# A change to a kernel

A Trainium2 kernel in raw Bass. Each change is traced through the code before it is run; then its result is given, and at the end why.

## The inputs

From the reference program:

~~~python
D_MODEL = 1024
BATCH = 1
SEQ = 256
DEPTH = 1
HEAD_DIM = 64
DSA_GROUPS = ((128, 1), (512, 4), (2048, 16))
DSA_HEADS_PER_GROUP = 4
DSA_HEADS = DSA_HEADS_PER_GROUP * len(DSA_GROUPS)
MOBA_HEADS = 8
MOBA_BLOCK = 256
MOBA_TOPK = 3
MOBA_Q_CHUNK = 64
D_FF = ((8 * D_MODEL // 3 + 127) // 128) * 128
DSA_WIDTH = DSA_HEADS * HEAD_DIM
MOBA_WIDTH = MOBA_HEADS * HEAD_DIM
DSA_OUT = DSA_HEADS_PER_GROUP * HEAD_DIM
IN_WIDTH = 3 * DSA_WIDTH + 3 * MOBA_WIDTH + 2 * D_MODEL
EPS = 1e-6
NEG = -1e30
f32 = jnp.float32
DEPTH_2 = 2
N_Q_A = 16
N_KV_A = 2
GROUP_A = N_Q_A // N_KV_A
WINDOW = 128
BLOCK = 128
N_H_B = 16
ROT_DIM = HEAD_DIM // 4
ROPE_THETA = 500000.0
D_FF_2 = -(-8 * D_MODEL // (3 * 256)) * 256
N_MIXERS = 2
N_A = (DEPTH_2 + 1) // 2
N_B = DEPTH_2 // 2
QKV_A = (N_Q_A + 2 * N_KV_A) * HEAD_DIM
QKV_B = 3 * N_H_B * HEAD_DIM
_drawn_inputs = setup_inputs
def setup_inputs(seed=0):
    out = dict(first_inputs(seed))
    for name, value in second_inputs(seed + 1).items():
        if name != "x":
            out[name + "_2"] = value
    return out
def setup_inputs(seed=0):
    import zlib
    import numpy as np
    out = dict(_drawn_inputs(seed))
    spreads = {}
    factors = {'norm_ffn1': 5.695,
     'norm_mix': 6.612,
     'norm_ffn2': 7.26,
     'norm_final': 2.768,
     'ada_b_2': 3.764,
     'norm1_g_2': 4.204,
     'q_norm_a_2': 8.0,
     'k_norm_a_2': 8.0,
     'sinks_a_2': 32.297,
     'norm2_g_2': 6.08}
    for name, (base, spread) in spreads.items():
        noise = np.random.default_rng([zlib.crc32(name.encode()), seed]).standard_normal(out[name].shape)
        drawn = base * np.exp(spread * noise) if base else spread * noise
        out[name] = __import__('jax').numpy.asarray(drawn.astype(out[name].dtype))
    for name, factor in factors.items():
        out[name] = (out[name] * factor).astype(out[name].dtype)
    return out
~~~

## The kernel

This version passes the check below. Parts that the changes do not touch are left out, as marked.

~~~python
from contextlib import ExitStack
import numpy as np
import concourse.bass as bass
from concourse import mybir
P = 128
S = 256
D = 1024
KD = D // P
FF = 2816
KF = FF // P
HD = 64
EPS = 1e-6
CH = 8
CW = CH * P
RAW = 6
RING = 7
# ... lines 17 to 38 left out
def ffn_order(n):
    outs = [(f"{w}{n}", f) for f in range(KF) for w in ("gate", "up")]
    return by_output(outs, KD, 4, 1 if n else KD)
def down_order(n):
    return by_output([(f"down{n}", m) for m in range(KD)], KF, 4, 2)
# ... lines 44 to 60 left out
STAGES = (("ffn0", ffn_order(0)), ("down0", down_order(0)), ("mix1", mix1_order()), ("up", up_order()),
          ("wout", by_output([("wout", m) for m in range(KD)], KD, 4, 1)),
          ("ffn1", ffn_order(1)), ("down1", down_order(1)), ("mix2", by_output(MIX2_OUTS, KD, 3, 1)), ("wo2", heads_order("wo2")),
          ("ffn2", ffn_order(2)), ("down2", down_order(2)), ("mix3", by_output(MIX3_OUTS, KD, 3, 1)), ("wo3", heads_order("wo3")),
          ("ffn3", ffn_order(3)), ("down3", down_order(3)))
TILES = [t for _, order in STAGES for t in order]
NW = len(TILES) // CH
assert len(TILES) % CH == 0
C0, _n = {}, 0
for _name, _order in STAGES:
    C0[_name] = _n // CH
    assert _n % CH == 0
    _n += len(_order)
# ... lines 74 to 79 stand in the diff
MARKS |= set(range(CH - 1, len(TILES), CH))
_rank = {i: n + 1 for n, i in enumerate(sorted(MARKS))}
for _o, _i in LAST.items():
    END[_o] = _rank[_i + 1 if _o[0] in PAIRED and _o[1] % 2 == 0 else _i]
CHUNK_END = [_rank[c * CH + CH - 1] for c in range(NW)]
NA = 2 * 6 * KD
# ... lines 86 to 107 left out
def constants():
# ... lines 109 to 127 left out
    half = HD // 8
    freq = np.power(np.float32(500000.0), -np.arange(half, dtype=np.float32) * np.float32(2.0) / np.float32(16))
    d = np.arange(P) % HD
    put("invf", np.where(d < 16, freq[d % half], 0.0))
# ... lines 132 to 135 left out
class Tally:
    def __init__(self, sem):
        self.sem, self.n = sem, 0
    def mark(self, step):
        step.then_inc(self.sem, 1)
        self.n += 1
SQUARES = [2 if s == 3 else 1 for s in range(7)]
# ... lines 143 to 146 left out
SCALED1 = {o: n + 1 for n, o in enumerate(o for o in MIX1_OUTS if o[0] not in PAIRED)}
VALUED1 = {o: n + 1 for n, o in enumerate(o for o in MIX1_OUTS if o[0] in PAIRED)}
# ... lines 149 to 159 left out
RES = ("down0", "wout", "down1", "wo2", "down2", "wo3", "down3")
def two_blocks(nc: bass.Bass, x_in, stream, ada, con_in, c_in, pos_in, out):
    with ExitStack() as ctx:
        def sb(name, shape, dt=F32, scope=ctx):
            return scope.enter_context(nc.sbuf_tensor(name, shape, dt))
# ... lines 165 to 177 stand in the diff
        gmod = sb("gmod", [P, 2, 2, KD])
        gfin = sb("gfin", [P, KD])
        shift = sb("shift", [P, 2, 2, KD, 2])
        Rb = sb("Rb", [P, S])
        Rf = sb("Rf", [P, S])
        ss = sb("ss", [P, 2, S])
        sq = sb("sq", [P, 2, 2, S])
        tiny = sb("tiny", [P, 64])
        rtok = sb("rtok", [P, 2])
        dg = sb("dg", [P, 2, S])
# ... lines 188 to 195 stand in the diff
            bcol = sb("bcol", [P, 3, 2], F32, scope)
            pos = sb("pos", [P, S], mybir.dt.int32, scope)
# ... lines 198 to 212 stand in the diff
            st1 = sb("st1", [P, 2, 12], F32, scope)
        with ExitStack() as scope:
            kT2 = sb("kT2", [P, S], F32, scope)
            kt2 = sb("kt2", [P, 5, S], F32, scope)
            vt2 = sb("vt2", [P, 2, S], F32, scope)
            v2 = sb("v2", [P, 2, P], F32, scope)
            q2 = sb("q2", [P, KD, S], F32, scope)
# ... lines 220 to 227 stand in the diff
            nsink = sb("nsink", [P, 16], F32, scope)
            dgk = sb("dgk", [P, 2, S], F32, scope)
        with ExitStack() as scope:
            k3 = sb("k3", [P, 2, 2, S], F32, scope)
            q3 = sb("q3", [P, 2, 2, S], F32, scope)
            vt3 = sb("vt3", [P, 2, 2, S], F32, scope)
            v3 = sb("v3", [P, 2, 2, P], F32, scope)
# ... lines 235 to 242 stand in the diff
        x_part = [sem(f"x_part{i}") for i in range(len(X_PARTS) - 1)]
        cond_in, pos_in_sem, ident_in, con_rest, stored = (sem(n) for n in ("cond_in", "pos_in", "ident_in", "con_rest", "stored"))
        hi_done, lo_done, gemm, ada_done = (sem(n) for n in ("hi_done", "lo_done", "gemm", "ada_done"))
        h_hi, h_lo, x_new, sq_done, ss_done = (sem(n) for n in ("h_hi", "h_lo", "x_new", "sq_done", "ss_done"))
        rs_sum, rs_var, rs_exp, rs_dg, rs_bc, rb_done, rf_done = (
            sem(n) for n in ("rs_sum", "rs_var", "rs_exp", "rs_dg", "rs_bc", "rb_done", "rf_done"))
        cond_ok, mod_ok, sh_hi, sh_lo, zeroed, warmed, x_closed = (
            sem(n) for n in ("cond_ok", "mod_ok", "sh_hi", "sh_lo", "zeroed", "warmed", "x_closed"))
        rope_arg, rope_sin, rope_ok = (sem(n) for n in ("rope_arg", "rope_sin", "rope_ok"))
        gu_scaled, sg_done, hid_f, hid_hi, hid_lo = (sem(n) for n in ("gu_scaled", "sg_done", "hid_f", "hid_hi", "hid_lo"))
        scaled1, valued1, bias1_ok, s1_done, low1, exp1, norm1, t1_done, pT1_ok, pv1_done, y1_hi, y1_lo, sig_ok, mg_sum, mg_hi, mg_lo = (
            sem(n) for n in ("scaled1", "valued1", "bias1_ok", "s1_done", "low1", "exp1", "norm1", "t1_done", "pT1_ok", "pv1_done",
                             "y1_hi", "y1_lo", "sig_ok", "mg_sum", "mg_hi", "mg_lo"))
        plain2, shifted2, vT2_done, v2_ok, x2_done, du2, exp2r, r2_ok, cos2, f2, dgk_ok, kb2_done, kT2_ok = (
            sem(n) for n in ("plain2", "shifted2", "vT2_done", "v2_ok", "x2_done", "du2", "exp2r", "r2_ok", "cos2", "f2", "dgk_ok", "kb2_done",
                             "kT2_ok"))
        nsink_ok, sink2, s2_done, low2, exp2, norm2, t2_done, pT2_ok, pv2_done, o2_hi, o2_lo = (
            sem(n) for n in ("nsink_ok", "sink2", "s2_done", "low2", "exp2", "norm2", "t2_done", "pT2_ok", "pv2_done", "o2_hi", "o2_lo"))
        plain3, shifted3, vT3_done, v3_ok, z3_done, zm3, ln3, sp3, zr_hi, zr_lo, c3_done, d3, exp3, pv3_done, o3_hi, o3_lo, tri_ok = (
            sem(n) for n in ("plain3", "shifted3", "vT3_done", "v3_ok", "z3_done", "zm3", "ln3", "sp3", "zr_hi", "zr_lo", "c3_done", "d3", "exp3",
                             "pv3_done", "o3_hi", "o3_lo", "tri_ok"))
        v_step, a_step, p_step = (Tally(sem(n)) for n in ("v_step", "a_step", "p_step"))
# ... lines 265 to 271 left out
        def gain(s, m):
# ... lines 273 to 276 left out
            layer, half = modulation(s)
            return gmod[:, layer, half, m:m + 1]
        def coef(r, m):
            if r in (0, 2):
                return 0.5
            if r == 1:
                return 1.0
            layer, half = divmod(r - 3, 2)
            o = half * 3 * KD + 2 * KD
            return mod[:, layer, o + m:o + m + 1]
        def res_bank(r, m):
            if r == 1 or r in (0, 4, 6):
                return (4 + m) % 8, 0
            if r == 2:
                return m, 0
            return (((5, 0, 1, 2) if r == 3 else (0, 1, 2, 3))[m // 2], m % 2 * S)
# ... lines 293 to 296 left out
        def mix1_bank(o):
            n = MIX1_OUTS.index(o)
            return n if n < 6 else (n - 6) % 3
        def mix2_bank(o):
            return (0, 1, 5, 3, 4, 6, 0, 1, 5, 0)[MIX2_OUTS.index(o)]
        def mix3_bank(o):
            n = MIX3_OUTS.index(o)
            return (5, 6)[n - 3] if n in (3, 4) else n % 3
        def tokens(tt):
            return slice(P * tt, P + 2 * P * tt)
        block = ctx.enter_context(nc.Block())
        @block.sync
        def _(e):
            def load_x(i):
                a, b = (NVEC + X_PARTS[i] * S if i else 0), NVEC + X_PARTS[i + 1] * S
                e.dma_start(vx[:, a:b], x_in[:, a:b]).then_inc(x_part[i], 16)
            load_x(0)
            for s, (kind, n) in enumerate(SEQ):
                slot = s % RAW
                if s == 0:
                    w = CW // 2
# ... lines 318 to 320 left out
                else:
                    if s >= RAW:
                        kind0, n0 = SEQ[s - RAW]
                        if kind0 == "w":
                            e.wait_ge(lo_done, n0 + 2)
# ... lines 326 to 345 left out
        def _(e):
            at = [0]
            def tiles(upto, begin, operand):
                while at[0] < upto:
                    i = at[0]
# ... lines 351 to 377 stand in the diff
            def normed(s, n):
                seen = set()
                def operand(o, kt):
                    if kt not in seen:
                        seen.add(kt)
                        e.wait_ge(h_hi, s * KD + kt + 1)
# ... lines 384 to 390 stand in the diff
                e.wait_ge(ss_done, sum_no(s, KD - 1, n - 1))
                if s == 0:
                    e.wait_ge(ident_in, 16)
                for i in range(n):
                    for tt in range(2):
                        mm = e.matmul(bank[:, 2 * i + tt:2 * i + tt + 1], ss[:, i, tt * P:(tt + 1) * P], k("ones", 0, 1),
                                      start=True, stop=True, skip_group_check=True)
                mm.then_inc(rs_sum, 1)
            def spread(s):
                n, bank = SQUARES[s], ps[:, rs_bank(s), :]
                e.wait_ge(rs_dg, s + 1)
                for i in range(n):
                    mm = e.matmul(bank[:, i * S:(i + 1) * S], k("ones"), dg[:, i, :], start=True, stop=True, skip_group_check=True)
                mm.then_inc(rs_bc, 1)
            def ffn(n):
                s, c0 = FFN_S[n], C0[f"ffn{n}"] * CH
                cols = S + 2 if n > 1 else S
                operand = normed(s, cols)
                def begin(o, new):
                    w, f = o
                    up = w[0] == "u"
                    if new:
                        if f >= 4 and not up:
                            e.wait_ge(gu_scaled, n * KF + f - 3)
# ... lines 415 to 420 left out
                tiles(c0 + CH + 4, begin, operand)
                sums(s)
                tiles(c0 + 3 * CH + 2, begin, operand)
                spread(s)
                tiles(c0 + 44 * CH, begin, operand)
            def down(n):
                c0 = C0[f"down{n}"] * CH
                r = RES.index(f"down{n}")
                seen = set()
                def begin(o, new):
# ... lines 431 to 443 stand in the diff
                    mm = e.transpose(dst[:, j * P:(j + 1) * P], src(j), k("ident"))
                return mm
            def times_values(pT, value, first, last):
                bank = ps[:, 7, :]
                for tt, cols in enumerate((slice(0, S), slice(P, S))):
                    for hh in range(2):
                        mm = e.matmul(bank[HD * hh:HD * hh + HD, cols], value(tt, hh), pT(hh)[:, S * tt:S + P * tt],
                                      start=first and tt == 0, stop=last and tt == 1, skip_group_check=True)
                return mm
            def mix1():
                c0 = C0["mix1"] * CH
                operand = normed(1, S)
                def begin(o, new):
# ... lines 457 to 465 left out
                    bank = mix1_bank(MIX1_OUTS[n])
                    return ps[:, bank, :] if o[0] in PAIRED else ps[:, bank, 0:S]
                def upto(tick, tile=0):
                    tiles(c0 + tick * CH + tile, begin, operand)
                def scores(q, jp, hh):
                    half = slice(HD * hh, HD * hh + HD)
# ... lines 472 to 474 left out
                    for tt in range(2):
                        for g in range(3):
                            i = 2 * g + jp
                            dst = ps[:, 3, g * P:(g + 1) * P] if tt == 0 else ps[:, 4 + g // 2, g % 2 * S:g % 2 * S + S]
                            mm = e.matmul(dst, q1[half, i, P * tt:P * tt + P], k1[half, i, 0:P + P * tt], start=True, stop=True,
                                          skip_group_check=True)
                    mm.then_inc(s1_done, 1)
                def pair_scores(p):
# ... lines 483 to 485 left out
                    for part in range(2):
                        for hh in range(2):
                            half = slice(HD * hh, HD * hh + HD)
                            mm = e.matmul(ps[:, 3 + hh, P * part:P + 2 * P * part], q1[half, i, P * part:P * part + P], k1[half, i, 0:P + P * part],
                                          start=True, stop=True, skip_group_check=True)
                    mm.then_inc(s1_done, 1)
# ... lines 492 to 495 left out
                def outputs(no, i, turned, first, last):
                    e.wait_ge(pT1_ok, turned)
                    times_values(lambda hh: pT1[:, hh, :], lambda tt, hh: v1[:, tt, i * P + HD * hh:i * P + HD * hh + HD], first,
                                 last).then_inc(pv1_done, 1)
# ... lines 500 to 539 left out
            def up():
                def begin(o, new):
                    w, m = o
                    b = w == "upb"
                    if new and not b:
                        if m in (0, 1):
                            e.wait_ge(y1_lo, 6)
                        elif m in (2, 3):
                            e.wait_ge(scaled1, len(SCALED1))
                        else:
                            e.wait_ge(mg_sum, m - 3)
# ... lines 551 to 557 stand in the diff
                def begin(o, new):
# ... lines 559 to 573 stand in the diff
                    if new and m % 2 == 0:
                        free(m)
                    b, off = res_bank(r, m)
                    return ps[:, b, off:off + S]
                def operand(o, kt):
                    if kt not in seen:
# ... lines 580 to 586 stand in the diff
                operand = normed(3, S + 2)
                def begin(o, new):
                    n = MIX2_OUTS.index(o)
                    if new and n in (0, 1):
                        e.wait_ge(x_new, 2 * KD + n + 1)
                    if new and n == 5:
                        e.wait_ge(v2_ok, 1)
                    if new and n >= 6:
                        e.wait_ge(plain2, (1, 2, 3, 7)[n - 6])
                    return ps[:, mix2_bank(o), 0:S + 2]
                def free(m):
                    if m < 6:
# ... lines 599 to 605 stand in the diff
                        tiles(c0 + tick * CH + tile, *products)
                def turn_queries(n, w1, w2):
                    e.wait_ge(shifted2, 1 + 2 * n + 2 if n else 2)
                    if n == 2:
                        e.wait_ge(kT2_ok, 1)
                    elif n:
                        e.wait_ge(du2, n)
                    bank = ps[:, 2, :]
                    e.matmul(bank[:, 0:S], k("perm"), w1, start=True, stop=True, skip_group_check=True)
                    for tt in range(2):
                        mm = e.matmul(bank[:, S + 2 * tt:S + 2 * tt + 2], w2[:, tt * P:(tt + 1) * P], k("blk"), start=True, stop=True,
                                      skip_group_check=True)
                    mm.then_inc(x2_done, 1)
                def key_roots():
                    e.wait_ge(dgk_ok, 1)
                    e.wait_ge(du2, 2)
                    for hh in range(2):
                        mm = e.matmul(ps[HD * hh:HD * hh + HD, 2, 0:S], k("ones", 0, HD), dgk[:, hh, :], start=True, stop=True,
                                      skip_group_check=True)
                    mm.then_inc(kb2_done, 1)
                def scores(i):
# ... lines 627 to 632 left out
                    for part in range(2):
                        for hh in range(2):
                            half = slice(HD * hh, HD * hh + HD)
                            mm = e.matmul(ps[:, 3 + hh, P * part:P + 2 * P * part], q2[half, i, P * part:P * part + P], kT2[half, 0:P + P * part],
                                          start=True, stop=True, skip_group_check=True)
                    mm.then_inc(s2_done, 1)
# ... lines 639 to 647 left out
                def outputs(i):
                    e.wait_ge(pT2_ok, 2 * i + 2)
                    if i:
                        e.wait_ge(o2_lo, i)
# ... lines 652 to 685 left out
            def mix3():
                c0 = C0["mix3"] * CH
                operand = normed(5, S + 2)
# ... lines 689 to 692 left out
                    if new and n >= 5:
                        e.wait_ge(plain3, {5: 2, 6: 0, 7: 1}.get(n, n - 3) + 1)
                    return ps[:, mix3_bank(o), 0:S + 2]
                def free(m):
                    if m < 6:
# ... lines 698 to 704 stand in the diff
                        tiles(c0 + tick * CH + tile, *products)
                def turn_values(i):
                    e.wait_ge(shifted3, 3 * i + 2)
                    if i > 1:
                        e.wait_ge(o3_lo, i - 1)
                    turn(ps[:, 7, :], lambda j: vt3[:, i % 2, 1, j * P:(j + 1) * P], 2).then_inc(vT3_done, 1)
                def scores(i):
# ... lines 712 to 715 left out
                    for part in range(2):
                        for hh in range(2):
                            half = slice(HD * hh, HD * hh + HD)
                            mm = e.matmul(ps[:, 3 + hh, S * part:S + P * part], k3[half, b, 1, P * part:P * part + P], q3[half, b, 1, P * part:S],
                                          start=True, stop=True, skip_group_check=True)
                    mm.then_inc(z3_done, 1)
                def behind(i):
                    for hh in range(2):
# ... lines 724 to 730 left out
                        for part in range(2):
                            e.matmul(c[:, 0:3 * P], trir[:], zr3[:, n, part, :], start=part == 0, stop=False, skip_group_check=True)
                        e.matmul(c[:, P:S], k("ones"), z3[:, n, 2, S:3 * P], start=False, stop=True, skip_group_check=True).then_inc(c3_done, 1)
# ... lines 734 to 757 left out
            for _ in range(WARM):
                mm = e.matmul(ps[:, 7, 0:S], dg[:, 0, 0:P], dg[:, 1, :], start=True, stop=True, skip_group_check=True)
            mm.then_inc(warmed, 1)
# ... lines 761 to 764 left out
            wout()
# ... lines 766 to 774 left out
        def _(e):
            at = [1]
            def lo(upto):
                while at[0] < len(SEQ) and (SEQ[at[0]][0] == "a" or SEQ[at[0]][1] <= upto):
                    s = at[0]
                    kind, n = SEQ[s]
                    slot = s % RAW
                    at[0] += 1
                    if kind == "w":
                        e.wait_ge(hi_done, n + 2)
                        e.tensor_tensor(wlo[:, n % RING, :], raw[:, slot, :], whi[:, n % RING, :].bitcast(F32), ALU.subtract).then_inc(lo_done, 1)
                    else:
# ... lines 787 to 790 left out
                        e.tensor_tensor_reduce(raw[:, slot, :], raw[:, slot, :], cond[:], 1.0, v("adab", n), ALU.mult, ALU.add,
                                               mod[:, layer, j:j + 1]).then_inc(ada_done, 1)
            def first_lo(i):
                w = CW // 2
                a = slice(i * w, (i + 1) * w)
                e.wait_ge(hi_done, i + 1)
                e.tensor_tensor(wlo[:, 0, a], raw[:, 0, a], whi[:, 0, a].bitcast(F32), ALU.subtract).then_inc(lo_done, 1)
            def operand_lo(s, m):
                e.wait_ge(h_hi, s * KD + m + 1)
                e.scalar_tensor_tensor(hlo[:, m, 0:S], x[:, m, :], gain(s, m), hhi[:, m, 0:S].bitcast(F32), ALU.mult,
                                       ALU.subtract).then_inc(h_lo, 1)
            def residual(r, m):
                b, o = res_bank(r, m)
# ... lines 804 to 809 stand in the diff
                    residual(r, m)
                lo(c)
                if r < 6:
                    for m in ms:
                        operand_lo(r + 1, m)
            def variance(s):
                n, bank = SQUARES[s], ps[:, rs_bank(s), :]
                e.wait_ge(rs_sum, s + 1)
                var = e.tensor_scalar(tiny[:, 4:6], bank[:, 0:2], 1.0 / D, EPS, ALU.mult, ALU.add)
                if n == 2:
                    v_step.mark(var)
                    v_step.mark(e.tensor_scalar(tiny[:, 6:8], bank[:, 2:4], 1.0 / D, None, ALU.mult))
                    e.wait_ge(v_step.sem, v_step.n)
                    var = e.scalar_tensor_tensor(tiny[:, 6:8], tiny[:, 4:6], EPS, tiny[:, 6:8], ALU.mult, ALU.add)
                var.then_inc(rs_var, 1)
            def newton(c, var, factor=None):
                y = c[2]
                v_step.mark(e.scalar_tensor_tensor(c[3], var, -0.5, c[2], ALU.mult, ALU.mult))
                if factor is not None:
                    y = c[1]
                    e.wait_ge(v_step.sem, v_step.n)
                    v_step.mark(e.tensor_scalar(c[1], c[2], factor, None, ALU.mult))
                e.wait_ge(v_step.sem, v_step.n)
                v_step.mark(e.tensor_tensor(c[4], c[3], c[2], ALU.mult))
                e.wait_ge(v_step.sem, v_step.n)
                return e.scalar_tensor_tensor(c[0], c[4], 1.5, y, ALU.add, ALU.mult)
            def inverse(s):
# ... lines 837 to 839 left out
                v_step.mark(newton(c, tiny[:, 4:4 + 2 * n]))
                e.wait_ge(v_step.sem, v_step.n)
                if s == 0:
                    e.wait_ge(warmed, 1)
                if s == 1:
                    v_step.mark(e.tensor_copy(rtok[:], tiny[:, 8:10]))
# ... lines 846 to 849 left out
            def modulate(j):
                layer, half = divmod(j, 2)
                o = half * 3 * KD
                e.wait_ge(ada_done, layer * 6 * KD + o + 3 * KD)
                g = e.scalar_tensor_tensor(gmod[:, layer, half, :], mod[:, layer, o + KD:o + 2 * KD], 1.0, v(("n1", "n2")[half], layer * KD, KD),
                                           ALU.add, ALU.mult)
                if j == 0:
                    v_step.mark(g)
                    e.wait_ge(v_step.sem, v_step.n)
                    e.tensor_tensor(gfin[:], gmod[:, 0, 0, :], v("g_fin", 0, KD), ALU.mult)
                e.tensor_copy(shift[:, layer, half, :, 0], mod[:, layer, o:o + KD]).then_inc(mod_ok, 1)
            def shift_lo(j):
                layer, half = divmod(j, 2)
                e.wait_ge(sh_hi, j + 1)
                e.tensor_tensor(hlo[:, :, S:S + 2], shift[:, layer, half, :, :], hhi[:, :, S:S + 2].bitcast(F32), ALU.subtract).then_inc(sh_lo, 1)
            def scale_gu(n, f):
# ... lines 866 to 869 left out
                if f >= 3:
                    e.wait_ge(hid_lo, n * KF + f - 2)
                if n > 1:
                    e.tensor_copy(bcol[:, b, :], ps[:, p:p + 2, S])
                e.tensor_tensor(gu[:, b, :, :], ps[:, p:p + 2, 0:S], Rb[:].unsqueeze(1).to_broadcast([P, 2, S]), ALU.mult).then_inc(gu_scaled, 1)
            def hidden(n, f):
                b = f % 3
                e.wait_ge(sg_done, n * KF + f + 1)
                if n > 1:
                    h = e.scalar_tensor_tensor(hidf[:, b, :], gu[:, b, 1, :], bcol[:, b, 1:2], sg[:, b, :], ALU.add, ALU.mult)
# ... lines 880 to 882 left out
            def hidden_lo(n, f):
                e.wait_ge(hid_hi, n * KF + f + 1)
                e.tensor_tensor(hidlo[:, f, :], hidf[:, f % 3, :], hidhi[:, f, :].bitcast(F32), ALU.subtract).then_inc(hid_lo, 1)
# ... lines 886 to 924 left out
            def rope_angles():
# ... lines 926 to 934 left out
                def then(step):
                    v_step.mark(step)
                    e.wait_ge(v_step.sem, v_step.n)
                then(e.tensor_copy(a, pos[:]))
                then(e.tensor_scalar(b, a, k("invf"), None, ALU.mult))
                then(e.tensor_scalar(c, b, 1.0 / (2 * pi), magic, ALU.mult, ALU.add))
                then(e.tensor_scalar(c, c, magic, None, ALU.subtract))
                for part in (c1, c2, c3):
                    then(e.scalar_tensor_tensor(b, c, -part, b, ALU.mult, ALU.add))
                then(e.tensor_scalar(a, b, pi / 2, -2 * pi, ALU.is_gt, ALU.mult))
                then(e.scalar_tensor_tensor(c, b, pi / 2, a, ALU.add, ALU.add))
# ... lines 946 to 953 left out
            def mix1():
                c0 = C0["mix1"]
                def scaled(o):
# ... lines 957 to 963 left out
                    elif w[0] == "q":
# ... lines 965 to 968 left out
                def softened(q, jp, hh):
# ... lines 970 to 974 left out
                    for g in range(3):
                        for tt in range(2):
# ... lines 977 to 979 left out
                            if g:
                                e.wait_ge(v_step.sem, v_step.n - (g == 1 or tt == 0))
                            t = e.tensor_tensor_reduce(s[:, g, tokens(tt)], src, bias, -1.0, init, ALU.add, ALU.min, mx[:, 2 * g + tt:2 * g + tt + 1])
                            if g < 2:
                                v_step.mark(t)
                            else:
                                t.then_inc(low1, 1)
                def normed(q, hh):
                    s, mx = sA[:, hh], st1[:, hh, :]
                    e.wait_ge(exp1, 2 * q + 2)
                    v_step.mark(e.reciprocal(mx[:, 8:10], mx[:, 6:8]))
                    e.wait_ge(v_step.sem, v_step.n)
# ... lines 992 to 994 left out
                def pair_softened(p):
# ... lines 996 to 999 left out
                    for hh in range(2):
                        for tt in range(2):
                            bias = bias1[:, (12 + 2 * p + hh) % BIASES, (P if tt == 0 else 0):S]
                            e.tensor_tensor_reduce(sA[:, hh, p % 2, tokens(tt)], ps[:, 3 + hh, tokens(tt)], bias, -1.0, 3e38, ALU.add, ALU.min,
                                                   st1[:, hh, tt:tt + 1]).then_inc(low1, 1)
                def pair_normed(p):
                    e.wait_ge(exp1, 8 + 4 * p + 4)
                    for hh in range(2):
                        v_step.mark(e.reciprocal(st1[:, hh, 4:6], st1[:, hh, 2:4]))
                    for hh in range(2):
                        e.wait_ge(v_step.sem, v_step.n - 1 + hh)
# ... lines 1011 to 1014 left out
                def heads_lo(n):
                    e.wait_ge(y1_hi, n + 1)
                    e.tensor_tensor(y1lo[:, n, :], ps[:, 7, 0:S], y1hi[:, n, :].bitcast(F32), ALU.subtract).then_inc(y1_lo, 1)
                ends, t = [], 0
                for n, o in enumerate(MIX1_OUTS):
                    t += 2 if o[0] in PAIRED else 1
                    ends.append(max(t - 1, 2))
                for t in range(46):
                    if t == 2:
                        variance(1)
                    for n, o in enumerate(MIX1_OUTS):
                        if ends[n] == t - 1 and o[0] not in PAIRED:
# ... lines 1027 to 1045 left out
            def up():
                c0 = C0["up"]
                def merged(m):
                    i = m % 2
                    bank = (4, 6, 2, 0)[m % 4]
# ... lines 1051 to 1055 left out
                    e.tensor_tensor(mg[:, i, 0, :], ps[:, bank, 0:S], gr[:, 0, m, :], ALU.mult)
                    v_step.mark(e.tensor_tensor(mg[:, i, 1, :], ps[:, bank + 1, 0:S], gr[:, 1, m, :], ALU.mult))
                    e.wait_ge(v_step.sem, v_step.n)
                    e.tensor_tensor(mg[:, i, 0, :], mg[:, i, 0, :], mg[:, i, 1, :], ALU.add).then_inc(mg_sum, 1)
                def merged_lo(m):
                    e.wait_ge(mg_hi, m + 1)
                    e.tensor_tensor(mglo[:, m, :], mg[:, m % 2, 0, :], mghi[:, m, :].bitcast(F32), ALU.subtract).then_inc(mg_lo, 1)
# ... lines 1063 to 1073 left out
            def wout():
                c0 = C0["wout"]
# ... lines 1076 to 1080 left out
            def mix2():
                c0 = C0["mix2"]
                e.tensor_scalar(nsink[:], v("sink", 0, 16), -1.0, None, ALU.mult).then_inc(nsink_ok, 1)
                def plain(o, dst, bias):
# ... lines 1085 to 1087 left out
                    bank = ps[:, mix2_bank(o), :]
                    e.tensor_copy(bias, bank[:, S:S + 1])
                    e.tensor_tensor(dst, bank[:, 0:S], Rb[:], ALU.mult).then_inc(plain2, 1)
                def partner(n, w, sin, st):
                    bank = ps[:, 2, :]
# ... lines 1093 to 1095 left out
                    e.tensor_tensor(w, bank[:, 0:S], rope[:, sin, :], ALU.mult)
                    e.tensor_scalar(st[:, 20:24], bank[:, S:S + 4], 1.0 / HD, EPS, ALU.mult, ALU.add).then_inc(du2, 1)
# ... lines 1098 to 1110 left out
                def softened(i):
# ... lines 1112 to 1115 left out
                    for hh in range(2):
                        for tt in range(2):
                            s = s2[:, b, hh, (1 if tt == 0 else 2 + P):(1 + P if tt == 0 else 2 + 3 * P)]
                            e.tensor_tensor_reduce(s, ps[:, 3 + hh, tokens(tt)], k("mask2", P if tt == 0 else 0, P + P * tt),
                                                   st[:, 2 * tt + hh:2 * tt + hh + 1], nsink[:, i + KD * hh:i + KD * hh + 1], ALU.add, ALU.min,
                                                   mx2[:, b, hh, tt:tt + 1]).then_inc(low2, 1)
                def normed(i):
# ... lines 1123 to 1126 left out
                    for hh in range(2):
                        e.wait_ge(v_step.sem, v_step.n - 1 + hh)
# ... lines 1129 to 1132 left out
                def heads_lo(i):
                    e.wait_ge(o2_hi, i + 1)
                    e.tensor_tensor(o2lo[:, i, :], ps[:, 7, 0:S], o2hi[:, i, :].bitcast(F32), ALU.subtract).then_inc(o2_lo, 1)
# ... lines 1136 to 1173 left out
            def mix3():
                c0 = C0["mix3"]
                def plain(o):
# ... lines 1177 to 1187 left out
                    bank = ps[:, mix3_bank(o), :]
                    e.tensor_scalar(st3[:, b, j:j + 1], bank[:, S:S + 1], HD ** -0.5 if w[0] == "q" else 1.0, None, ALU.mult)
                    e.tensor_tensor((k3, q3, vt3)[j][:, b, 0, :], bank[:, 0:S], Rb[:], ALU.mult).then_inc(plain3, 1)
                def masked(i):
# ... lines 1192 to 1194 left out
                    for hh in range(2):
                        e.tensor_tensor(z3[:, 2 * (i % 2) + hh, 0, :], ps[:, 3 + hh, 0:3 * P], k("dmask"), ALU.add).then_inc(zm3, 1)
                def softplus(i):
                    for hh in range(2):
                        z = z3[:, 2 * (i % 2) + hh]
                        e.wait_ge(ln3, 2 * i + hh + 1)
                        e.scalar_tensor_tensor(z[:, 2, :], z[:, 0, :], 0.0, z[:, 1, :], ALU.max, ALU.add).then_inc(sp3, 1)
# ... lines 1202 to 1214 left out
                def heads_lo(i):
                    e.wait_ge(o3_hi, i + 1)
                    e.tensor_tensor(o3lo[:, i, :], ps[:, 7, 0:S], o3hi[:, i, :].bitcast(F32), ALU.subtract).then_inc(o3_lo, 1)
# ... lines 1218 to 1270 left out
        def _(e):
            at = [1]
            def hi(upto):
                while at[0] < len(SEQ) and (SEQ[at[0]][0] == "a" or SEQ[at[0]][1] <= upto):
# ... lines 1275 to 1277 left out
                    if kind == "w":
                        landed(e, s)
                        if n >= RING:
                            e.wait_ge(gemm, CHUNK_END[n - RING])
                        e.activation(whi[:, n % RING, :], raw[:, s % RAW, :], ACT.Copy).then_inc(hi_done, 1)
            def first_hi(i):
# ... lines 1284 to 1286 left out
                e.activation(whi[:, 0, a], raw[:, 0, a], ACT.Copy).then_inc(hi_done, 1)
            def exp_ln_table():
                e.add_instruction(mybir.InstLoadActFuncSet(name=nc.get_next_instruction_name(), act_func_set_id=EXP_LN_SET))
            def operand_hi(s, m):
# ... lines 1291 to 1294 left out
                e.activation(hhi[:, m, 0:S], x[:, m, :], ACT.Copy, scale=gain(s, m)).then_inc(h_hi, 1)
# ... lines 1296 to 1306 left out
            def estimate(s):
# ... lines 1308 to 1311 left out
                e.wait_ge(a_step.sem, a_step.n)
                e.activation(c[2], c[1], ACT.Exp, scale=-0.5).then_inc(rs_exp, 1)
            def roots(s):
                bank = ps[:, rs_bank(s), :]
                e.wait_ge(rs_bc, s + 1)
                e.activation(Rb[:], bank[:, 0:S], ACT.Copy).then_inc(rb_done, 1)
                if SQUARES[s] == 2:
                    e.activation(Rf[:], bank[:, S:2 * S], ACT.Copy).then_inc(rf_done, 1)
            def shift_hi(j):
                layer, half = divmod(j, 2)
                e.wait_ge(mod_ok, j + 1)
                e.wait_ge(gemm, END[(f"up{(j + 1) // 2 + 1}", 21)] if j != 1 and j != 3 else END[(("q2", 7), ("q3", 7))[j // 2]])
                e.activation(hhi[:, :, S:S + 2], shift[:, layer, half, :, :], ACT.Copy).then_inc(sh_hi, 1)
            def gated(n, f):
                b = f % 3
                e.wait_ge(gu_scaled, n * KF + f + 1)
                e.activation(sg[:, b, :], gu[:, b, 0, :], ACT.Silu, bias=bcol[:, b, 0:1] if n > 1 else 0.0).then_inc(sg_done, 1)
            def hidden_hi(n, f):
                e.wait_ge(hid_f, n * KF + f + 1)
                e.activation(hidhi[:, f, :], hidf[:, f % 3, :], ACT.Copy).then_inc(hid_hi, 1)
# ... lines 1332 to 1371 left out
            def mix1():
                c0 = C0["mix1"]
                def values(i, o):
# ... lines 1375 to 1377 left out
                    bank = ps[:, mix1_bank(o), :]
# ... lines 1379 to 1398 left out
                def heads_hi(n, product):
                    e.wait_ge(pv1_done, product)
                    e.activation(y1hi[:, n, :], ps[:, 7, 0:S], ACT.Copy).then_inc(y1_hi, 1)
# ... lines 1402 to 1437 left out
            def up():
                c0 = C0["up"]
                def merged_hi(m):
                    e.wait_ge(mg_sum, m + 1)
                    e.activation(mghi[:, m, :], mg[:, m % 2, 0, :], ACT.Copy).then_inc(mg_hi, 1)
# ... lines 1443 to 1455 left out
            def wout():
# ... lines 1457 to 1463 left out
            def mix2():
                c0 = C0["mix2"]
                def shifted(no, w1, w2, w0, bias):
                    e.wait_ge(plain2, no)
                    e.activation(w1, w0, ACT.Identity, bias=bias).then_inc(shifted2, 1)
                    if w2 is not None:
                        e.activation(w2, w0, ACT.Square, bias=bias).then_inc(shifted2, 1)
                def estimate_roots(n, st):
                    e.wait_ge(du2, n + 1)
                    a_step.mark(e.activation(st[:, 4:8], st[:, 20:24], ACT.Ln))
                    e.wait_ge(a_step.sem, a_step.n)
# ... lines 1475 to 1488 left out
                def heads_hi(i):
                    e.wait_ge(pv2_done, i + 1)
                    e.activation(o2hi[:, i, :], ps[:, 7, 0:S], ACT.Copy).then_inc(o2_hi, 1)
# ... lines 1492 to 1524 left out
            def mix3():
# ... lines 1526 to 1533 left out
                def log_terms(i):
                    for hh in range(2):
# ... lines 1536 to 1538 left out
                        e.wait_ge(a_step.sem, a_step.n)
                        a_step.mark(e.activation(z[:, 1, :], z[:, 1, :], ACT.Exp, scale=-1.0))
                        e.wait_ge(a_step.sem, a_step.n)
# ... lines 1542 to 1552 left out
                def heads_hi(i):
                    e.wait_ge(pv3_done, i + 1)
                    e.activation(o3hi[:, i, :], ps[:, 7, 0:S], ACT.Copy).then_inc(o3_hi, 1)
# ... lines 1556 to 1615 left out
        def _(e):
            def sums(s, ms):
                for m in ms:
                    for i in range(SQUARES[s]):
# ... lines 1620 to 1622 left out
                        e.tensor_tensor(ss[:, i, :], sq[:, i, m % 2, :], ss[:, i, :], ALU.add).then_inc(ss_done, 1)
            def biases():
                e.wait_ge(con_rest, 16)
                e.wait_ge(gemm, END[("down0", 7)])
# ... lines 1627 to 1631 left out
            def close(m):
# ... lines 1633 to 1636 left out
                e.wait_ge(p_step.sem, p_step.n)
# ... lines 1638 to 1643 left out
            def rotated(n, w0, w3, w4):
                e.wait_ge(cos2, n + 1)
                e.wait_ge(du2, n + 1)
                e.tensor_tensor(w0, w3, w4, ALU.add).then_inc(f2, 1)
# ... lines 1648 to 1674 left out
def layout(inputs):
# ... lines 1676 to 1685 left out
    heads = np.arange(16 * HD).reshape(2, KD, HD).transpose(1, 0, 2).reshape(-1)
# ... lines 1687 to 1691 left out
    for i, ((name, m), kt) in enumerate(TILES):
# ... lines 1693 to 1725 left out
~~~

## The check

Each version is built for the chip and then run in the instruction-level simulator with its race detector on. The run must end, and the outputs must be finite and agree with the reference within bounds. A version can fail by a data race, a semaphore race, a deadlock, NaN or inf, wrong values, a read of memory that it has not written, or a refusal by the build. The simulator fills memory that was never written with NaN and refuses most reads of bytes that still belong to an earlier tile. The race detector takes semaphore waits and drains, with what follows from them, as order. Queue order serves between TensorE's matmuls and transposes, except in the row-tile case below; on another engine it does not order a compute instruction's write after an earlier compute instruction's read, whatever the distance. It also counts as data races, when nothing orders them, two engines on one PSUM bank and 32-partition quadrant, reads included; two matmuls from different row tiles of one tiling mode into one bank and quadrant; and two Pool instructions in which different Q7 cores both read or both write the same 16 partitions, the cores being counted from each operand's start partition. A wait on an engine's compute instruction covers its earlier compute instructions. Most reads of SBUF or PSUM bytes last written under another tensor's name are refused, padding included.

## Change 1, to the kernel above

~~~diff
--- before.py
+++ after.py
@@ -74,6 +74,7 @@
 LAST = {o: i for i, (o, k) in enumerate(TILES)}
 FIRST = {o: i for i, (o, k) in reversed(list(enumerate(TILES)))}
 PAIRED = ("va", "vb")
+HALVED = ("down0", "wout", "down1", "down2", "down3")
 MARKS, END, CHUNK_END = set(), {}, []
 for _o, _i in LAST.items():
     MARKS.add(_i + 1 if _o[0] in PAIRED and _o[1] % 2 == 0 else _i)
@@ -165,13 +166,13 @@
         def sem(name):
             return ctx.enter_context(nc.semaphore(name))
         raw = sb("raw", [P, RAW, CW])
-        whi = sb("whi", [P, RING, CW], F32R)
-        wlo = sb("wlo", [P, RING, CW], F32R)
+        w2 = sb("w2", [P, RING, 2, CW], F32R)
+        whi, wlo = w2[:, :, 0, :], w2[:, :, 1, :]
         vx = sb("vx", [P, NVEC + KD * S])
         vec = vx[:, 0:NVEC]
         x = vx[:, NVEC:].rearrange("p (m t) -> p m t", m=KD)
-        hhi = sb("hhi", [P, KD, S + 2], F32R)
-        hlo = sb("hlo", [P, KD, S + 2], F32R)
+        h2 = sb("h2", [P, KD, 2, S + 2], F32R)
+        hhi, hlo = h2[:, :, 0, :], h2[:, :, 1, :]
         con = sb("con", [P, NCON])
         cond = sb("cond", [P, D])
         mod = sb("mod", [P, 2, 6 * KD])
@@ -188,8 +189,8 @@
         rope = sb("rope", [P, 4, S])
         ps = ctx.enter_context(nc.psum_tensor("ps", [P, 8, 512], F32))
         with ExitStack() as scope:
-            hidhi = sb("hidhi", [P, KF, S], F32R, scope)
-            hidlo = sb("hidlo", [P, KF, S], F32R, scope)
+            hidp = sb("hidp", [P, KF, 2, S], F32R, scope)
+            hidhi, hidlo = hidp[:, :, 0, :], hidp[:, :, 1, :]
             gu = sb("gu", [P, 3, 2, S], F32, scope)
             sg = sb("sg", [P, 3, S], F32, scope)
             hidf = sb("hidf", [P, 3, S], F32, scope)
@@ -198,15 +199,15 @@
             rt = sb("rt", [P, 3, S], F32, scope)
         with ExitStack() as scope:
             with ExitStack() as inner:
-                mghi = sb("mghi", [P, KD, S], F32R, inner)
-                mglo = sb("mglo", [P, KD, S], F32R, inner)
+                mgp = sb("mgp", [P, KD, 2, S], F32R, inner)
+                mghi, mglo = mgp[:, :, 0, :], mgp[:, :, 1, :]
                 mg = sb("mg", [P, 2, 2, S], F32, inner)
             q1 = sb("q1", [P, 10, S], F32, scope)
             k1 = sb("k1", [P, 10, S], F32, scope)
             v1 = sb("v1", [P, 2, 10 * P], F32, scope)
             gr = sb("gr", [P, 2, KD, S], F32, scope)
-            y1hi = sb("y1hi", [P, 6, S], F32R, scope)
-            y1lo = sb("y1lo", [P, 6, S], F32R, scope)
+            y1p = sb("y1p", [P, 6, 2, S], F32R, scope)
+            y1hi, y1lo = y1p[:, :, 0, :], y1p[:, :, 1, :]
             bias1 = sb("bias1", [P, BIASES, S], F32, scope)
             sA = sb("sA", [P, 2, 3, 3 * P], F32, scope)
             pT1 = sb("pT1", [P, 2, 3 * P], F32, scope)
@@ -220,8 +221,8 @@
             qt2 = sb("qt2", [P, TURNS, 4, S], F32, scope)
             s2 = sb("s2", [P, 4, 2, 2 + 3 * P], F32, scope)
             pT2 = sb("pT2", [P, 2, 2, 3 * P], F32, scope)
-            o2hi = sb("o2hi", [P, KD, S], F32R, scope)
-            o2lo = sb("o2lo", [P, KD, S], F32R, scope)
+            o2p = sb("o2p", [P, KD, 2, S], F32R, scope)
+            o2hi, o2lo = o2p[:, :, 0, :], o2p[:, :, 1, :]
             st2 = sb("st2", [P, KD, 32], F32, scope)
             mx2 = sb("mx2", [P, 4, 2, 6], F32, scope)
             stk = sb("stk", [P, 32], F32, scope)
@@ -235,8 +236,8 @@
             z3 = sb("z3", [P, 4, 4, 3 * P], F32, scope)
             zr3 = sb("zr3", [P, 4, 2, 3 * P], F32R, scope)
             trir = sb("trir", [P, P], F32R, scope)
-            o3hi = sb("o3hi", [P, KD, S], F32R, scope)
-            o3lo = sb("o3lo", [P, KD, S], F32R, scope)
+            o3p = sb("o3p", [P, KD, 2, S], F32R, scope)
+            o3hi, o3lo = o3p[:, :, 0, :], o3p[:, :, 1, :]
             st3 = sb("st3", [P, 2, 4], F32, scope)
         raw_in = [sem(f"raw_in{i}") for i in range(RAW)]
         first_in = [sem(f"first_in{i}") for i in range(2)]
@@ -351,27 +352,37 @@
                     o, kt = TILES[i]
                     c, j = divmod(i, CH)
                     bank = begin(o, i == FIRST[o])
-                    r_hi, r_lo = operand(o, kt)
-                    if j == 0 or i == CH // 2 and c == 0:
-                        e.wait_ge(hi_done, c + 2 if i else 1)
+                    r = operand(o, kt)
+                    half = j == 0 or i == CH // 2 and c == 0
+                    wh, wl = (w[:, c % RING, j * P:(j + (2 if o[0] in PAIRED else 1)) * P] for w in (whi, wlo))
                     if o[0] in PAIRED:
-                        wh, wl = (w[:, c % RING, j * P:(j + 2) * P] for w in (whi, wlo))
+                        if half:
+                            e.wait_ge(hi_done, c + 2)
                         for tt in range(2):
-                            b, x_hi, x_lo = bank[:, tt * S:tt * S + S], r_hi[:, tt * P:tt * P + P], r_lo[:, tt * P:tt * P + P]
+                            b, x_hi, x_lo = bank[:, tt * S:tt * S + S], r[:, 0, tt * P:tt * P + P], r[:, 1, tt * P:tt * P + P]
                             e.matmul(b, x_hi, wh, start=kt == 0 and tt == 0, stop=False, skip_group_check=True)
-                            if j == 0 and tt == 0:
+                            if half and tt == 0:
                                 e.wait_ge(lo_done, c + 2)
                             e.matmul(b, x_hi, wl, start=False, stop=False, skip_group_check=True)
                             mm = e.matmul(b, x_lo, wh, start=False, stop=kt == KD - 1, skip_group_check=True)
                         at[0] = i + 2
+                    elif o[0] in HALVED:
+                        if half:
+                            e.wait_ge(hi_done, c + 2)
+                        e.matmul(bank.rearrange("p (i t) -> p i t", i=2), wh, r, start=i == FIRST[o], stop=False, skip_group_check=True)
+                        if half:
+                            e.wait_ge(lo_done, c + 2)
+                        mm = e.matmul(bank[:, 0:S], wl, r[:, 0, :], start=False, stop=i == LAST[o], skip_group_check=True)
+                        at[0] = i + 1
                     else:
-                        wh, wl = (w[:, c % RING, j * P:(j + 1) * P] for w in (whi, wlo))
                         shared = o[0] in ("wo2", "wo3") and o[1] % 2 == 1
-                        e.matmul(bank, wh, r_hi, start=i == FIRST[o] and not shared, stop=False, skip_group_check=True)
-                        e.matmul(bank, wh, r_lo, start=False, stop=False, skip_group_check=True)
-                        if j == 0 or i == CH // 2 and c == 0:
+                        if half:
+                            e.wait_ge(hi_done, c + 2 if i else 1)
+                        e.matmul(bank, wh, r[:, 0, :], start=i == FIRST[o] and not shared, stop=False, skip_group_check=True)
+                        e.matmul(bank, wh, r[:, 1, :], start=False, stop=False, skip_group_check=True)
+                        if half:
                             e.wait_ge(lo_done, c + 2 if i else 1)
-                        mm = e.matmul(bank, wl, r_hi, start=False, stop=i == LAST[o], skip_group_check=True)
+                        mm = e.matmul(bank, wl, r[:, 0, :], start=False, stop=i == LAST[o], skip_group_check=True)
                         at[0] = i + 1
                     if at[0] - 1 in MARKS:
                         mm.then_inc(gemm, 1)
@@ -384,7 +395,7 @@
                         e.wait_ge(h_lo, s * KD + kt + 1)
                         if n > S and kt == 0:
                             e.wait_ge(sh_lo, s - 2)
-                    return hhi[:, kt, 0:n], hlo[:, kt, 0:n]
+                    return h2[:, kt, :, 0:n]
                 return operand
             def sums(s):
                 n, bank = SQUARES[s], ps[:, rs_bank(s), :]
@@ -431,13 +442,13 @@
                     m = o[1]
                     if new and m % 2 == 0:
                         e.wait_ge(gu_scaled, n * KF + 19 + m // 2)
-                    return ps[:, res_bank(r, m)[0], 0:S]
+                    return ps[:, res_bank(r, m)[0], :]
                 def operand(o, kt):
                     if kt not in seen:
                         seen.add(kt)
                         e.wait_ge(hid_hi, n * KF + kt + 1)
                         e.wait_ge(hid_lo, n * KF + kt + 1)
-                    return hidhi[:, kt, :], hidlo[:, kt, :]
+                    return hidp[:, kt, :, :]
                 tiles(c0 + 22 * CH, begin, operand)
             def turn(dst, src, n):
                 for j in range(n):
@@ -551,7 +562,7 @@
                     return ps[:, (4, 6, 2, 0)[m % 4] + b, 0:S]
                 def operand(o, kt):
                     n = kt + (2 if o[0] == "upb" else 0)
-                    return y1hi[:, n, :], y1lo[:, n, :]
+                    return y1p[:, n, :, :]
                 tiles((C0["up"] + 6) * CH, begin, operand)
             def wout():
                 seen = set()
@@ -559,15 +570,15 @@
                     m = o[1]
                     if new and m % 2 == 0:
                         e.wait_ge(mg_sum, (5, 6, 8, 7)[m // 2])
-                    return ps[:, (4 + m) % 8, 0:S]
+                    return ps[:, (4 + m) % 8, :]
                 def operand(o, kt):
                     if kt not in seen:
                         seen.add(kt)
                         e.wait_ge(mg_hi, kt + 1)
                         e.wait_ge(mg_lo, kt + 1)
-                    return mghi[:, kt, :], mglo[:, kt, :]
+                    return mgp[:, kt, :, :]
                 tiles((C0["wout"] + 8) * CH, begin, operand)
-            def heads_product(r, o_hi, o_lo, hi_ok, lo_ok, free):
+            def heads_product(r, heads, hi_ok, lo_ok, free):
                 seen = set()
                 def begin(o, new):
                     m = o[1]
@@ -580,7 +591,7 @@
                         seen.add(kt)
                         e.wait_ge(hi_ok, kt + 1)
                         e.wait_ge(lo_ok, kt + 1)
-                    return o_hi[:, kt, :], o_lo[:, kt, :]
+                    return heads[:, kt, :, :]
                 return begin, operand
             def mix2():
                 c0 = C0["mix2"] * CH
@@ -599,7 +610,7 @@
                         e.wait_ge(plain2, (9, 10, 8)[m // 2])
                     else:
                         e.wait_ge(du2, 9)
-                products = heads_product(3, o2hi, o2lo, o2_hi, o2_lo, free)
+                products = heads_product(3, o2p, o2_hi, o2_lo, free)
                 def upto(tick, tile=0):
                     tiles(c0 + min(tick * CH + tile, 10 * CH), begin, operand)
                     if tick >= 10:
@@ -698,7 +709,7 @@
                         e.wait_ge(plain3, 22 + m // 2)
                     else:
                         e.wait_ge(zm3, 16)
-                products = heads_product(5, o3hi, o3lo, o3_hi, o3_lo, free)
+                products = heads_product(5, o3p, o3_hi, o3_lo, free)
                 def upto(tick, tile=0):
                     tiles(c0 + min(tick * CH + tile, 24 * CH), begin, operand)
                     if tick >= 24:
@@ -804,6 +815,9 @@
                 e.wait_ge(gemm, END[(RES[r], m | 1 if r in (3, 5) else m)])
                 if r == 3:
                     e.wait_ge(x_closed, m + 1)
+                if r not in (3, 5):
+                    v_step.mark(e.scalar_tensor_tensor(x[:, m, :], ps[:, b, S:2 * S], coef(r, m), x[:, m, :], ALU.mult, ALU.add))
+                    e.wait_ge(v_step.sem, v_step.n)
                 e.scalar_tensor_tensor(x[:, m, :], ps[:, b, o:o + S], coef(r, m), x[:, m, :], ALU.mult, ALU.add).then_inc(x_new, 1)
             def residuals(r, ms, c):
                 for m in ms:
~~~

### Trace

1. Hunks in order.
   - New tuple `HALVED` names down0, wout, down1, down2, down3.
   - `whi`/`wlo`, `hhi`/`hlo`, `hidhi`/`hidlo`, `mghi`/`mglo`, `y1hi`/`y1lo`, `o2hi`/`o2lo` and `o3hi`/`o3lo` each become views of one interleaved tensor (`w2`, `h2`, `hidp`, `mgp`, `y1p`, `o2p`, `o3p`).
   - `tiles` takes one operand `r` of shape [P, 2, n]. It gains a HALVED branch with one 512-column matmul and one 256-column matmul. The PAIRED and other branches index `r`.
   - `normed`, `down`, `up`, `wout` and `heads_product` return the pair. `down` and `wout` return whole banks.
   - `residual` gains an STT on columns S:2S, with a `v_step` mark and wait.

2. Space. `w2` holds 7*2*1024*4 = 57344 bytes, as the two rings did. `h2` holds 8*2*258*4 = 16512 = 2*8256. `hidp` holds 22*2*1024 = 45056 = 2*22528. The others are likewise exact doubles, so every later tensor keeps its offset.

3. Views. `whi = w2[:, :, 0, :]` is [P, 7, 1024], and `whi[:, n % RING, :].bitcast(F32)` slices an AP. `x` is already an AP view indexed as `x[:, m, :]`. `hlo[:, :, S:S+2]` is [P, 8, 2] with a step of 516 elements along the same partition. Dim 0 still steps one row, and fp32 starts remain multiples of 4. Does the Python name `w2` collide? `turn_queries(n, w1, w2)` and `shifted(no, w1, w2, w0, bias)` rebind it only as parameters, and `whi`/`wlo` are formed at once.

4. Do interleaved bytes open a hazard against tensors of other scopes at the same addresses? `hidp` covers the same 0..45056 span, but hi and lo parts sit elsewhere inside it. A `hidden` write of ffn1 comes after `gu_scaled`, which follows ffn1 matmuls, hence all wout matmuls, which waited for `mg_hi` and `mg_lo`. In the other direction, `biases` waits for `END[("down0", 7)]`, after every read of `hidp`. Early write `nsink` lies at 17408 + TURNS*4096 + 12352 + 6144 + 16384 + more, past 45056 for any TURNS. `trir` lies past k3, q3, vt3, v3, z3, zr3 = 51200 bytes at least. The lines that write the sink column of `s2` are left out; a write placed after the last down1 matmul is safe in either layout.

5. Weight waits in `tiles`. At i = 0, ffn0 takes the last branch: `hi_done` 1, two matmuls, `lo_done` 1. At i = 4, c = 0: `half` is true, and both waits are for 2. For down0, c > 0, so `half` is j == 0 and each wait is c + 2, as before: the first chunk counts twice. PAIRED tiles are never in chunk 0; their hi wait precedes both matmuls and the lo wait precedes `wl` at tt = 0. No wait is lost.

6. HALVED matmul legality. `r` is `hidp[:, kt, :, :]` or `mgp[:, kt, :, :]`, [128, 2, 256], 512 moving columns. The output is `bank.rearrange("p (i t) -> p i t", i=2)`, [128, 2, 256], 2048 bytes. The Trainium skill's PSUM page allows one matmul up to 512 fp32 columns in one bank, so it fits exactly. Stationary `wh` is [P, 128] F32R, and both shapes match. The page does not speak of three-dimensional free shapes beyond the general element steps.

7. Accumulation, output m = 0 of down0, bank 4. At kt = 0, `start=True` clears the bank's bits and writes 512 columns: wh*hi in 0:256, wh*lo in 256:512. `wl` with start=False adds wl*hi to 0:256. At kt = 1 both halves accumulate; at kt = 21 the same. The sum of halves is wh*hi + wh*lo + wl*hi, the old product. Does columns 256:512 never seeing stop=True matter? Stop has no effect on the chip, and `skip_group_check=True` is set. The printed `times_values` also ends with a stop over only P:S of its 0:S group before ACT reads 0:S.

8. Does a neighbour output share a bank? For r = 0, 1, 4, 6 `(4 + m) % 8` gives 4,5,6,7,0,1,2,3; for r = 2 it gives m. Eight distinct banks, all with offset 0. wo2 and wo3, which put two outputs in a bank, are not in HALVED and keep `off:off + S`.

9. Are the upper halves free? wout m = 0 waits `mg_sum` 5, merged(4), which read banks 4 and 5. m = 2 waits 6, banks 6,7; m = 4 waits 8, merged(7), banks 0,1; m = 6 waits 7, merged(6), banks 2,3. All match whole banks. down waits `gu_scaled` n*22+19+m//2; `scale_gu` reads columns S of its banks before the increment. The `bcol` copy precedes the marked instruction, and a wait covers earlier ones. `Rf` in S:2S is read only for s = 3, after down1's residuals and long before down2.

10. Non-halved branches. `r[:, 0, :]` from `h2[:, kt, :, 0:n]` is [P, 258] for `S + 2` and meets a bank slice of 258. Up has `y1p[:, n, :, :]`, 256 against `0:S`. PAIRED takes `r[:, 1, tt*P:tt*P+P]`, [P, 128] stationary. `heads[:, kt, :, :]` with `o2p` and `o3p` matches both call sites. Each part of `o2p` and `o3p` is read after its own hi and lo waits, and `up` waits for `y1_lo` 6.

11. Residual. `r not in (3, 5)` is exactly down0, wout, down1, down2, down3. The first STT reads ps[:, b, 256:512] and x, writes x, and is marked. The skill warns that a same-engine read-after-write needs a semaphore; `e.wait_ge(v_step.sem, v_step.n)` supplies it, closing write-after-write too. One operand is in PSUM and one in SBUF. The gemm wait stands before the added STT, so PE has finished the bank, and ACT and Pool readers of x are behind the same chain as the old write.

12. Consumers. `x_new` is incremented once, on the second STT, so counts such as `2 * KD + n + 1` hold, and the count covers the earlier PSUM read. Could the 40 extra `v_step` counts upset others? Printed waits use `v_step.n`, or it minus 1, right after their own marks on the same engine, and only DVE increments it. The count only rises. Any other reader of those PSUM banks would miss the lo half, but no printed line is one.

13. Weighing. The riskiest new access is the DVE pair on x and on the bank's upper half; it is closed by the gemm wait and the `v_step` wait. The remaining doubts are the builder's view of the three-dimensional matmul operands and the unprinted lines. The forecast is that the version passes.

Verdict before the run: it passes the check (chance of passing: 88 in 100).

### Result

The version passed the check. It also gave the right result on a Trainium2 chip.

## Why change 1 passed

A near version was refused by the build:

~~~text
AssertionError: Matmult output 0 (ps): the access pattern [[4096, 128], [0, 2], [1, 256]] ([step, count] pairs, steps in elements) names some elements more than once. No semaphore wait can go between two writes of one instruction, and bass does not define which of them stays (an accumulating DMA loses additions). Name each element once, or split the instruction into several, each waiting for the one before to complete.
  line 347, in two_blocks: @block.tensor
  line 773, in _: ffn(0)
  line 433, in ffn: tiles(c0 + CH + 4, begin, operand)
  line 378, in tiles: mm = e.matmul(twice(bank), wh, r, start=False, stop=last, skip_group_check=True)
~~~

From that version to this one:

~~~diff
--- before.py
+++ after.py
@@ -75,4 +75,5 @@
 FIRST = {o: i for i, (o, k) in reversed(list(enumerate(TILES)))}
 PAIRED = ("va", "vb")
+HALVED = ("down0", "wout", "down1", "down2", "down3")
 MARKS, END, CHUNK_END = set(), {}, []
 for _o, _i in LAST.items():
@@ -303,6 +304,4 @@
             n = MIX3_OUTS.index(o)
             return (5, 6)[n - 3] if n in (3, 4) else n % 3
-        def twice(bank):
-            return bank.unsqueeze(1).to_broadcast([P, 2, S])
         def tokens(tt):
             return slice(P * tt, P + 2 * P * tt)
@@ -355,34 +354,34 @@
                     bank = begin(o, i == FIRST[o])
                     r = operand(o, kt)
-                    n = r.shape[2]
                     half = j == 0 or i == CH // 2 and c == 0
+                    wh, wl = (w[:, c % RING, j * P:(j + (2 if o[0] in PAIRED else 1)) * P] for w in (whi, wlo))
                     if o[0] in PAIRED:
-                        wp = w2[:, c % RING, :, j * P:(j + 2) * P]
                         if half:
                             e.wait_ge(hi_done, c + 2)
                         for tt in range(2):
                             b, x_hi, x_lo = bank[:, tt * S:tt * S + S], r[:, 0, tt * P:tt * P + P], r[:, 1, tt * P:tt * P + P]
-                            e.matmul(b, x_lo, wp[:, 0, :], start=kt == 0 and tt == 0, stop=False, skip_group_check=True)
+                            e.matmul(b, x_hi, wh, start=kt == 0 and tt == 0, stop=False, skip_group_check=True)
                             if half and tt == 0:
                                 e.wait_ge(lo_done, c + 2)
-                            mm = e.matmul(twice(b), x_hi, wp, start=False, stop=kt == KD - 1, skip_group_check=True)
+                            e.matmul(b, x_hi, wl, start=False, stop=False, skip_group_check=True)
+                            mm = e.matmul(b, x_lo, wh, start=False, stop=kt == KD - 1, skip_group_check=True)
                         at[0] = i + 2
+                    elif o[0] in HALVED:
+                        if half:
+                            e.wait_ge(hi_done, c + 2)
+                        e.matmul(bank.rearrange("p (i t) -> p i t", i=2), wh, r, start=i == FIRST[o], stop=False, skip_group_check=True)
+                        if half:
+                            e.wait_ge(lo_done, c + 2)
+                        mm = e.matmul(bank[:, 0:S], wl, r[:, 0, :], start=False, stop=i == LAST[o], skip_group_check=True)
+                        at[0] = i + 1
                     else:
-                        wh, wl = (w[:, c % RING, j * P:(j + 1) * P] for w in (whi, wlo))
                         shared = o[0] in ("wo2", "wo3") and o[1] % 2 == 1
-                        first, last = i == FIRST[o] and not shared, i == LAST[o]
-                        if n == S:
-                            if half:
-                                e.wait_ge(lo_done, c + 2 if i else 1)
-                            e.matmul(bank, wl, r[:, 0, :], start=first, stop=False, skip_group_check=True)
-                            mm = e.matmul(twice(bank), wh, r, start=False, stop=last, skip_group_check=True)
-                        else:
-                            if half:
-                                e.wait_ge(hi_done, c + 2)
-                            e.matmul(bank, wh, r[:, 0, :], start=first, stop=False, skip_group_check=True)
-                            e.matmul(bank, wh, r[:, 1, :], start=False, stop=False, skip_group_check=True)
-                            if half:
-                                e.wait_ge(lo_done, c + 2)
-                            mm = e.matmul(bank, wl, r[:, 0, :], start=False, stop=last, skip_group_check=True)
+                        if half:
+                            e.wait_ge(hi_done, c + 2 if i else 1)
+                        e.matmul(bank, wh, r[:, 0, :], start=i == FIRST[o] and not shared, stop=False, skip_group_check=True)
+                        e.matmul(bank, wh, r[:, 1, :], start=False, stop=False, skip_group_check=True)
+                        if half:
+                            e.wait_ge(lo_done, c + 2 if i else 1)
+                        mm = e.matmul(bank, wl, r[:, 0, :], start=False, stop=i == LAST[o], skip_group_check=True)
                         at[0] = i + 1
                     if at[0] - 1 in MARKS:
@@ -444,5 +443,5 @@
                     if new and m % 2 == 0:
                         e.wait_ge(gu_scaled, n * KF + 19 + m // 2)
-                    return ps[:, res_bank(r, m)[0], 0:S]
+                    return ps[:, res_bank(r, m)[0], :]
                 def operand(o, kt):
                     if kt not in seen:
@@ -572,5 +571,5 @@
                     if new and m % 2 == 0:
                         e.wait_ge(mg_sum, (5, 6, 8, 7)[m // 2])
-                    return ps[:, (4 + m) % 8, 0:S]
+                    return ps[:, (4 + m) % 8, :]
                 def operand(o, kt):
                     if kt not in seen:
@@ -817,4 +816,7 @@
                 if r == 3:
                     e.wait_ge(x_closed, m + 1)
+                if r not in (3, 5):
+                    v_step.mark(e.scalar_tensor_tensor(x[:, m, :], ps[:, b, S:2 * S], coef(r, m), x[:, m, :], ALU.mult, ALU.add))
+                    e.wait_ge(v_step.sem, v_step.n)
                 e.scalar_tensor_tensor(x[:, m, :], ps[:, b, o:o + S], coef(r, m), x[:, m, :], ALU.mult, ALU.add).then_inc(x_new, 1)
             def residuals(r, ms, c):
~~~

The change could most easily have broken where `r`, a pair of 2 by 256 columns, meets the output of one matmul. The version sends it to `bank.rearrange("p (i t) -> p i t", i=2)`, and `down` and `wout` now return the whole bank, `ps[:, res_bank(r, m)[0], :]` and `ps[:, (4 + m) % 8, :]`. The output has 512 distinct columns: the hi product in 0:256, the lo product in 256:512. The PSUM page allows 512 fp32 columns, one bank, per matmul.

The near version gave `twice(bank)`, a broadcast with step 0 and count 2. It hoped that one instruction would add both products into the same 256 columns. The build refused that output, `[0, 2], [1, 256]`, because it names elements more than once. This rule comes from the message; the PSUM and TensorE pages state none for a matmul output. The refusal came in `ffn(0)`, whose tiles now have two separate matmuls into `bank` in place of that one, with `r[:, 0, :]` and `r[:, 1, :]`, and three in all with the one for `wl`.

Splitting the sum moves the addition to `residual`. There `ps[:, b, S:2 * S]` is added into x, marked on `v_step` and waited for before the second addition reads x. The VectorE page says that a same-engine read-after-write needs such a semaphore. The guard `if r not in (3, 5)` matches `HALVED` exactly, so wo2 and wo3, two outputs to a bank, stay out.

The trace in hindsight. The forecast was right. Steps 6 to 8 decided it, with step 11 for the split sum: 512 distinct columns, eight separate banks, and a `v_step` wait between the two additions. The recounts hold: 57344, 16512 and 45056 bytes, 51200 bytes before `trir`, and 5 times 8 = 40 extra `v_step` counts. The result settles the doubt in step 13 about three-dimensional matmul operands, and that in step 7 about columns 256:512 without stop=True. Step 9 rested partly on left-out lines: the bank index `p` in `scale_gu` and `rs_bank` are not printed. Step 4 left the sink column of `s2` open for the same reason.

To carry over. When one matmul is widened to take a hi and lo pair, check that its output pattern names each PSUM element once within one bank, and that every reader of the bank adds both halves with a semaphore between dependent VectorE additions.
